# A change to a kernel

A Trainium2 kernel in raw Bass. Each change is traced through the code before it is run; then its result is given, and at the end why.

## The inputs

From the reference program:

~~~python
D_MODEL = 2048
BATCH = 1
SEQ = 256
DEPTH = 1
HEAD_DIM = 128
A_HEADS = 12
DILATED_PATTERNS = ((128, 1), (512, 4), (2048, 16))
B_HEADS = 8
M_HEADS = 4
M_HEAD_DIM = 256
MEM_LEN = 256
A_WIDTH = A_HEADS * HEAD_DIM
B_WIDTH = B_HEADS * HEAD_DIM
M_WIDTH = M_HEADS * M_HEAD_DIM
N_BRANCH = 3
BLK = 128
REL_BUCKETS = 32
REL_MAX_DIST = 2048
EPS = 1e-6
IN_WIDTHS = (A_WIDTH, A_WIDTH, A_WIDTH, A_WIDTH,
             B_WIDTH, B_WIDTH, B_WIDTH, B_WIDTH, B_HEADS,
             M_WIDTH, M_WIDTH, N_BRANCH * D_MODEL)
IN_COLS = 4 * A_WIDTH + 4 * B_WIDTH + B_HEADS + 2 * M_WIDTH + N_BRANCH * D_MODEL
kernel_name = "hybrid_gated_dilated_fox_memory_block"
_drawn_inputs = setup_inputs
def setup_inputs(seed: int = 0) -> dict:
    key = jax.random.key(seed)
    ks = jax.random.split(key, 20)
    f32 = jnp.float32
    def gain(k, shape):
        return 1.0 + 0.02 * jax.random.normal(k, shape, f32)
    return {
        "x": jax.random.normal(ks[0], (BATCH, SEQ, D_MODEL), f32),
        "mem": jax.random.normal(ks[1], (BATCH, MEM_LEN, D_MODEL), f32),
        "norm_g": gain(ks[2], (DEPTH, D_MODEL)),
        "mem_norm_g": gain(ks[3], (DEPTH, D_MODEL)),
        "w_in": jax.random.normal(ks[4], (DEPTH, D_MODEL, IN_COLS), f32) * D_MODEL ** -0.5,
        "b_forget": jnp.linspace(2.0, 6.0, B_HEADS, dtype=f32)[None]
                    + 0.1 * jax.random.normal(ks[5], (DEPTH, B_HEADS), f32),
        "b_gate": 0.02 * jax.random.normal(ks[6], (DEPTH, N_BRANCH, D_MODEL), f32),
        "rel_bias": 0.1 * jax.random.normal(ks[7], (REL_BUCKETS, A_HEADS), f32),
        "q_norm_a": gain(ks[8], (DEPTH, HEAD_DIM)),
        "k_norm_a": gain(ks[9], (DEPTH, HEAD_DIM)),
        "q_norm_b": gain(ks[10], (DEPTH, HEAD_DIM)),
        "k_norm_b": gain(ks[11], (DEPTH, HEAD_DIM)),
        "q_norm_m": gain(ks[12], (DEPTH, M_HEAD_DIM)),
        "k_norm_m": gain(ks[13], (DEPTH, M_HEAD_DIM)),
        "w_mem_kv": jax.random.normal(ks[14], (DEPTH, D_MODEL, 2 * M_WIDTH), f32) * D_MODEL ** -0.5,
        "w_proj_a": jax.random.normal(ks[15], (DEPTH, A_WIDTH, D_MODEL), f32) * A_WIDTH ** -0.5,
        "w_proj_b": jax.random.normal(ks[16], (DEPTH, B_WIDTH, D_MODEL), f32) * B_WIDTH ** -0.5,
        "w_proj_m": jax.random.normal(ks[17], (DEPTH, M_WIDTH, D_MODEL), f32) * M_WIDTH ** -0.5,
        "w_out": jax.random.normal(ks[18], (DEPTH, D_MODEL, D_MODEL), f32) * D_MODEL ** -0.5,
    }
def setup_inputs(seed=0):
    import zlib
    import numpy as np
    out = dict(_drawn_inputs(seed))
    spreads = {}
    factors = {'norm_g': 8.0,
     'mem_norm_g': 8.0,
     'b_gate': 8.0,
     'rel_bias': 8.0,
     'q_norm_a': 8.0,
     'k_norm_a': 8.0,
     'q_norm_b': 8.0,
     'k_norm_b': 8.0,
     'q_norm_m': 8.0,
     'k_norm_m': 8.0}
    for name, (base, spread) in spreads.items():
        noise = np.random.default_rng([zlib.crc32(name.encode()), seed]).standard_normal(out[name].shape)
        drawn = base * np.exp(spread * noise) if base else spread * noise
        out[name] = __import__('jax').numpy.asarray(drawn.astype(out[name].dtype))
    for name, factor in factors.items():
        out[name] = (out[name] * factor).astype(out[name].dtype)
    return out
~~~

## The kernel

This version passes the check below. Parts that the changes do not touch are left out, as marked.

~~~python
import math
import numpy as np
import concourse.bass as bass
from concourse import mybir
from concourse.alu_op_type import AluOpType as ALU
F32 = mybir.dt.float32
F32R = mybir.dt.float32r
ACT = mybir.ActivationFunctionType
AX = mybir.AxisListType
P = 128
D = 2048
S = 256
TT = S // P
KT = D // P
CW = 512
A_HEADS, B_HEADS, M_HEADS, HD, MD = 12, 8, 4, 128, 256
AW, BW, MW = A_HEADS * HD, B_HEADS * HD, M_HEADS * MD
B0 = 4 * AW
F0 = B0 + 4 * BW
M0 = F0 + B_HEADS
# ... lines 21 to 27 left out
UK = 2
RING = 4
CU = KT // UK
BODY_U = 4 * CU
PROJ_K = (MW // P, AW // P, BW // P)
MERGE_U = 3 * CU + sum(PROJ_K) // UK
M_GROUPS = MW // CW
A_GROUPS = AW // CW
B_GROUPS = BW // CW
AB_GROUPS = A_GROUPS + B_GROUPS
GROUPS = M_GROUPS + AB_GROUPS
NCH = D // CW
OZ_M, OZ_A, OZ_B = 0, PROJ_K[0], PROJ_K[0] + PROJ_K[1]
SEG = 3 * P
S_SCORES = 1
S_PV = 14
U_Z = (2, 3)
U_LOGITS = (3, 5)
U_PROBS = (4, 6)
U_OZ = (17, 18)
U_SQ = (10, 18)
U_NORM = (13, 21)
U_TURN = (15, 23)
# ... lines 51 to 54 left out
L_TURN = (11, 15)
U_PROBT = 9
U_PCOPY = 14
L_PROBT = 8
L_OZT = 13
L_MERGEDT = 6
U_OZT = 19
U_SPLIT = (26, 27)
# ... lines 63 to 74 stand in the diff
    def sb(name, shape, dt=F32):
        return nc.alloc_sbuf_tensor(name, shape, dt)
    hT = [sb("hT_hi", [P, KT, S], F32R), sb("hT_lo", [P, KT, S], F32R)]
    mT = [sb("mT_hi", [P, KT, S], F32R), sb("mT_lo", [P, KT, S], F32R)]
# ... lines 79 to 82 left out
    group = sb("group", [P, 8 * 1024])
    def part(at, n):
        return group[:, at:at + n]
    qT = part(0, 1024).rearrange("p (t b s) -> p t b s", t=TT, b=4)
    kT = part(1024, 1024).rearrange("p (i t b s) -> p t b i s", i=4, t=TT, b=4)
    v_sb = part(2048, 1024).rearrange("p (t c) -> p t c", t=TT)
    silz = part(3072, 1024).rearrange("p (t c) -> p t c", t=TT)
    qn = part(4096, 1024).rearrange("p (t c) -> p t c", t=TT)
# ... lines 91 to 93 left out
    squares32 = part(5120 + 4 * SEG, 1024)
    prob_blocks = {"m": 4 * TT, "ab": 4 * 3}
# ... lines 96 to 101 stand in the diff
    x_sb = part(2 * D, 2 * D).rearrange("p (t d) -> p t d", t=TT)
    mem_sb = part(0, 2 * D).rearrange("p (t c) -> p t c", t=TT)
    waste = part(3 * D, D)
    fbT = part(5120, S)[0:2 * B_HEADS]
    cT = part(5120, S)[0:B_HEADS]
    gates = [part(at, 1024).rearrange("p (t c) -> p t c", t=TT) for at in (4096, 1024, 2048)]
    merged, product = silz, qn
    gate_b = part(5120 + 4 * SEG, 3 * CW).rearrange("p (i c) -> p i c", i=3)
    res = [part(0, 1024), part(1024, 1024), part(5120, 1024), part(5120 + 4 * SEG, 1024)]
    res = [r.rearrange("p (t c) -> p t c", t=TT) for r in res]
    cst = sb("cst", [P, P + S + S])
    ident = cst[:, 0:P]
# ... lines 114 to 126 left out
    ccol = sb("ccol", [P, TT, B_HEADS])
    half = sb("half", [P, 8])
# ... lines 129 to 134 stand in the diff
    hrx = sb("hrx", [P, TT])
    ss = sb("ss", [P, 8])
# ... lines 137 to 142 left out
    rden = sb("rden", [P, 8])
    rel_dram = nc.dram_tensor("rel_by_distance", (A_HEADS, SEG), F32, kind="Internal").ap()
# ... lines 145 to 150 stand in the diff
    side = [nc.alloc_psum_tensor(f"side{i}", [P, CW], F32) for i in range(4)]
    x_banks = side + acc[1] + side[0:2]
# ... lines 153 to 158 left out
    g_in, mem_in = sem("g_in"), [sem(f"mem_in{i}") for i in range(2)]
    ident_in, cst_in = sem("ident_in"), sem("cst_in")
    small_in, wf_in = sem("small_in"), sem("wf_in")
    hi_done, lo_done, unit_used = sem("hi_done"), sem("lo_done"), sem("unit_used")
    tail_done = sem("tail_done")
    chunk_taken = sem("chunk_taken")
    scores_done, logits_done, probs_done = sem("scores_done"), sem("logits_done"), sem("probs_done")
    probT_copied, pv_done = sem("probT_copied"), sem("pv_done")
    inv_done, rden_done, oz_done = sem("inv_done"), sem("rden_done"), sem("oz_done")
    oz_turned, oz_out, oz_in = sem("oz_turned"), sem("oz_out"), sem("oz_in")
    oz_hi, oz_lo = sem("oz_hi"), sem("oz_lo")
    m_turned, m_out, m_in = sem("m_turned"), sem("m_out"), sem("m_in")
    squares, sums, means, roots = sem("squares"), sem("sums"), sem("means"), sem("roots")
    turned, turn_out = sem("turned"), sem("turn_out")
    prob_turned, prob_out, prob_in = sem("prob_turned"), sem("prob_out"), sem("prob_in")
    qT_in, kT_in, q_scaled = sem("qT_in"), sem("kT_in"), sem("q_scaled")
# ... lines 175 to 177 left out
    mixed, mergedT_done, m_hi, m_lo = sem("mixed"), sem("mergedT_done"), sem("m_hi"), sem("m_lo")
# ... lines 179 to 185 stand in the diff
    out_v = out.rearrange("b (t p) d -> (b p) t d", p=P)
    x_c = x.rearrange("b (t p) d -> (b p) t d", p=P)
    w_in_v = w_in.rearrange("l (k p) n -> (l p) k n", p=P)
    w_kv_v = w_mem_kv.rearrange("l (k p) n -> (l p) k n", p=P)
    w_pa = w_proj_a.rearrange("l (k p) n -> (l p) k n", p=P)
    w_pb = w_proj_b.rearrange("l (k p) n -> (l p) k n", p=P)
    w_pm = w_proj_m.rearrange("l (k p) n -> (l p) k n", p=P)
# ... lines 193 to 203 stand in the diff
    with block as block:
        @block.sync
        def _(sp):
            sp.dma_start(ident, consts[:, 0:P]).then_inc(ident_in, 16)
            sp.dma_start(gx_rows, norm_g.rearrange("l (k p) -> (l k) p", p=P)).then_inc(g_in, 16)
            def load(view, col, k, slot):
                sp.dma_start(raw[:, slot], view[:, k:k + LK, bass.ds(col, CW)]).then_inc(load_in[slot], 16)
            def mem_half(i):
                cols = slice(i * D // 2, (i + 1) * D // 2)
                sp.dma_start(mem_sb[:, :, cols], mem_v[:, :, cols]).then_inc(mem_in[i], 16)
            def sp_x(b):
                sp.dma_start(x_sb[:, :, x_cols(b)], x_v[:, :, x_cols(b)]).then_inc(x_in[b], 16)
            def loads(chunks, u0, before, beside=None):
                i = 0
                for view, col, tiles in chunks:
                    for k in range(0, tiles, LK):
# ... lines 220 to 224 left out
                        if before is None and i == 0:
# ... lines 226 to 228 left out
                            sp.dma_start(raw[:, 0, UK:], view[:, UK:LK, bass.ds(col, CW)]).then_inc(load_in[0], 16)
# ... lines 230 to 236 left out
                        else:
# ... lines 238 to 302 stand in the diff
                        oz_turn(g - 1, i)
                loads([(w, c, KT) for w, c in body_chunks(kind, b)], u0, before, beside)
# ... lines 305 to 329 left out
        def _(pool):
            pool.memset(half[:], -0.5).then_inc(pre["half"], 1)
            pool.wait_ge(pre["half"], 1)
            pool.memset(rel[32:33, :], 1.0).then_inc(pre["rel"], 1)
# ... lines 334 to 343 stand in the diff
            with pool.Fori(2 * M_GROUPS, 2 * GROUPS) as i:
# ... lines 345 to 347 left out
        def _(act):
            def hi(u0, s, lc, before=BODY_U):
# ... lines 350 to 387 left out
            def gather_bias(g, piece):
                c0, n, d0 = ((0, 2 * P, 0), (P, P, 2 * P))[piece]
                src = bass.AP(rel_dram.tensor, g * 4 * SEG + P - 1 + c0, [[SEG, 4], [-1, P], [1, n]])
                act.dma_start(bias_dram[g, :, :, d0:d0 + n].rearrange("p h c -> h p c"), src).then_inc(bias_out, 16)
            def beside_first(s):
                for i, (u, c0, n) in enumerate(U_SUMX[0]):
                    if s == u:
# ... lines 395 to 417 stand in the diff
                if s == 17:
                    act.wait_ge(pre["vneg"], 1)
                    act.activation(ls[3][:], ls[2][:], ACT.Exp).then_inc(pre["e"], 1)
                if s == 15:
                    act.wait_ge(pre["dvec"], 1)
                    act.activation(dvec, side[2][0:A_HEADS, 0:SEG], ACT.Copy).then_inc(pre["dvec_sb"], 1)
# ... lines 424 to 432 left out
                if s == 25:
                    act.wait_ge(pre["crow_sb"], 1)
# ... lines 435 to 441 stand in the diff
                if s == U_FORGET[1]:
                    keep_forget(0)
            def keep_forget(i):
# ... lines 445 to 451 stand in the diff
                    act.wait_ge(pre["rootx"], 1)
# ... lines 453 to 463 stand in the diff
            def scale_q(kind, g):
# ... lines 465 to 472 stand in the diff
                blocks = part(0, 1024).rearrange("p (n i s) -> p n i s", i=4, s=32)
                if kind == "m":
                    for i in range(2):
                        o = act.activation(blocks[:, i::2], landed[:, i::2], ACT.Copy,
                                           scale=gq[:, AB_GROUPS + i:AB_GROUPS + i + 1])
# ... lines 478 to 480 left out
                o.then_inc(q_scaled, 1)
            def exps(kind, a, step):
                act.wait_ge(logits_done, 2 * a + step + 1)
                if kind == "m":
                    if a > 0:
                        act.wait_ge(pv_done, 2 * a)
                        act.wait_ge(oz_out, 64 * a)
                    else:
                        act.wait_ge(forget_out, 16 * B_GROUPS)
                    for t in range(TT):
                        i = 2 * step + t
                        o = act.activation(probs_m[:, step, t], side[step][:, t * S:(t + 1) * S], ACT.Exp,
                                           bias=rmin[:, i:i + 1], scale=-1.0, accum_out=den[:, i:i + 1])
                else:
                    for h in (2 * step, 2 * step + 1):
                        for i, c0, n in ((2 * h, 0, 2 * P), (2 * h + 1, 2 * P, P)):
                            o = act.activation(probs[:, h, c0:c0 + n], probs[:, h, c0:c0 + n], ACT.Exp,
                                               bias=rmin[:, i:i + 1], scale=-1.0, accum_out=den[:, i:i + 1])
                o.then_inc(probs_done, 1)
            def split_oz(k0, a, t):
                act.wait_ge(oz_in, 16 * a + 16)
                act.wait_ge(pre["fb"], 1)
# ... lines 503 to 512 stand in the diff
                    if attn is None and s < CU:
                        tokens_hi(s)
                    hi(u0, s, lc)
# ... lines 516 to 522 stand in the diff
                        if s == 0:
                            keep_forget(1)
                        for i in range(1, A_GROUPS):
                            if s in U_GATHER_LATER[i - 1]:
# ... lines 527 to 533 stand in the diff
                    if attn is not None and kind == "ab" and s == U_BIAS:
                        act.wait_ge(turn_out, 64 * (2 * g + 2))
# ... lines 536 to 609 left out
        def _(dve):
# ... lines 611 to 620 left out
            def chain(name, n, ins):
                ins.then_inc(pre[name], 1)
                dve.wait_ge(pre[name], n)
# ... lines 624 to 636 left out
            def norm_sums(g, norm, kind):
# ... lines 638 to 641 left out
                dve.wait_ge(sums, norm + 1)
                dve.tensor_scalar(ms[:, 0:2 * heads], ss[:, 0:2 * heads], 1.0 / dim, EPS, ALU.mult, ALU.add)\
                   .then_inc(means, 1)
            def normalise(kind, norm, w, t):
                heads, dim = (4, HD) if kind == "ab" else (2, MD)
                dve.wait_ge(roots, norm + 1)
                if fixed(norm, 1):
                    dve.wait_ge(pre["rootm"], 1)
# ... lines 650 to 668 stand in the diff
                dve.scalar_tensor_tensor(silz[:, t], silz[:, t], 1.0, acc[1][t][:], ALU.add, ALU.mult)\
                   .then_inc(chunk_taken, 1)
            def logits(kind, a, step):
                dve.wait_ge(scores_done, 2 * a + step + 1)
                if kind == "m":
                    dve.tensor_reduce(rmin[:, 2 * step:2 * step + 2], side[step][:].rearrange("p (t c) -> p t c", t=TT),
                                      AX.X, ALU.min).then_inc(logits_done, 1)
                    return
                dve.wait_ge(bias_in, 16 * (a - M_GROUPS) + 16)
                dve.wait_ge(pv_done, 2 * a)
                dve.wait_ge(oz_out, 64 * a)
# ... lines 680 to 686 left out
            def turn_probs(kind, a):
# ... lines 688 to 695 stand in the diff
                dve.wait_ge(prob_in, 16 * a + 16)
                dve.tensor_copy(prob_flat[kind].rearrange("p (n i s) -> p n i s", i=4, s=32),
                                prob_squares[kind].rearrange("p (i n s) -> p n i s", i=4, s=32))\
                   .then_inc(probT_copied, 2)
            def half_inverse(kind, a):
# ... lines 701 to 704 left out
                for t in range(TT):
                    first = t if kind == "m" else 1 - t
# ... lines 707 to 725 left out
            def turn_oz(a):
                dve.wait_ge(oz_done, 2 * a + 2)
                if not fixed(a, 0):
                    dve.wait_ge(oz_out, 64 * a)
                dve.transpose(oz_squares.rearrange("p (j n s) -> p n j s", j=4, s=32),
                              silz.rearrange("p t (b j s) -> p (t b) j s", b=4, j=4)).then_inc(oz_turned, 1)
            def split_oz(k0, a, t):
                dve.wait_ge(oz_hi, 2 * a + t + 1)
# ... lines 734 to 752 stand in the diff
                    hh = 4 * i + h
# ... lines 754 to 762 left out
            def beside_first(s):
# ... lines 764 to 766 left out
                if s == 8:
                    dve.wait_ge(pre["sumx0"], 3)
                    dve.wait_ge(pre["sumx1"], 3)
                    dve.reduce_sum(ssx[:, 0:2], sqx[:], AX.X).then_inc(pre["sumx"], 1)
# ... lines 771 to 774 left out
                    for i in range(AB_GROUPS):
                        c = 0 if i < A_GROUPS else 2
                        dve.scalar_tensor_tensor(gq[:, i:i + 1], gains[:, c:c + 1], -HD ** -0.5,
                                                 gains[:, c + 1:c + 2], ALU.mult, ALU.mult)
# ... lines 779 to 785 stand in the diff
                    dve.wait_ge(pre["rootx"], 1)
                    dve.tensor_scalar(hrx[:], rsx[:, 0:2], 0.5, None, ALU.mult).then_inc(pre["halfx"], 1)
# ... lines 788 to 803 stand in the diff
                if s == 16:
                    dve.wait_ge(pre["fb"], 1)
                    both = side[1][:, 0:TT * 2 * B_HEADS].rearrange("p (t w h) -> p t w h", t=TT, w=2)
# ... lines 807 to 829 left out
                if s == 23:
                    dve.wait_ge(pre["ccol"], 1)
                    dve.tensor_copy(ccol[:].rearrange("p t h -> p (t h)"), side[0][:, 0:TT * B_HEADS])\
                       .then_inc(pre["ccol_sb"], 1)
                    dve.tensor_copy(cT, side[1][0:B_HEADS, 0:S]).then_inc(pre["crow_sb"], 1)
                if s in U_FORGET:
                    i = U_FORGET.index(s)
                    dve.wait_ge(pre[f"crow_in{i}"], 16)
# ... lines 838 to 843 stand in the diff
                    if attn is None and s < CU:
                        tokens_lo(s)
                    lo(u0, s)
                    if s == 9 and kind == "ab":
                        dve.wait_ge(q_scaled, g)
                        dve.wait_ge(pre["gains"], 1)
                        dve.tensor_copy(gcur[:], gq[:, bass.ds(b, 1)]).then_inc(gains_set, 1)
                    if attn is None:
                        beside_first(s)
# ... lines 853 to 878 stand in the diff
            body("m", 0, None)
# ... lines 880 to 884 left out
            c0 = 4 * GROUPS
            def mix_last(n, t, c):
                dve.wait_ge(unit_used, m0 + n * MERGE_U + MERGE_U)
# ... lines 888 to 975 left out
        def _(pe):
# ... lines 977 to 1004 left out
            def scores(kind, a, step):
# ... lines 1006 to 1016 left out
                else:
                    for h in (2 * step, 2 * step + 1):
                        pe.matmul(side[h][:, 0:S], qT[:, 1, h], kT[:, :, h], start=True, stop=True)
                        o = pe.matmul(side[h][:, S:SEG], qT[:, 0, h], kT[:, 0, h], start=True, stop=True)
# ... lines 1021 to 1027 stand in the diff
                        for k in range(TT):
                            o = pe.matmul(bank[:, t * MD:(t + 1) * MD], probs_m[:, step, t, k * P:(k + 1) * P],
                                          v_sb[:, k, step * MD:(step + 1) * MD], start=k == 0, stop=k == 1)
                else:
                    for j in range(2):
# ... lines 1033 to 1038 left out
                        o = pe.matmul(bank[:, j * S:j * S + P], probs[:, h, 2 * P:], v_sb[:, 0, cols],
# ... lines 1040 to 1049 stand in the diff
                pe.wait_ge(x_in[b], 16)
                for j in range(X_COLS[b] // 256, X_COLS[b + 1] // 256):
                    if j >= 6:
                        pe.wait_ge(pre["x_lo"], 2 * (j - 5))
# ... lines 1054 to 1065 left out
            pe.transpose(acc[0][1][:, KT:2 * KT], gm_rows, ident[0:KT, 0:KT]).then_inc(pre["gxT"], 1)
            keep_clock(4)
            tokens_T(0)
            keep_clock(10)
# ... lines 1070 to 1088 stand in the diff
                                  skip_group_check=True)
                        o = pe.matmul(side[0][0:B_HEADS, 0:S], wf_hi[:, k], hT[1][:, k], start=False,
                                      stop=k == KT - 1, skip_group_check=True)
                    o.then_inc(pre["fbT"], 1)
# ... lines 1093 to 1113 left out
            def body(kind, g, attn):
                u0 = g * BODY_U
                for s in range(BODY_U):
# ... lines 1117 to 1119 left out
                    else:
                        attention(*attn, s)
# ... lines 1122 to 1131 stand in the diff
            body("ab", 2, ("m", 1, OZ_M + 4))
# ... lines 1133 to 1135 left out
            c0 = 4 * GROUPS
# ... lines 1137 to 1205 left out
~~~

## The check

Each version is built for the chip and then run in the instruction-level simulator with its race detector on. The run must end, and the outputs must be finite and agree with the reference within bounds. A version can fail by a data race, a semaphore race, a deadlock, NaN or inf, wrong values, a read of memory that it has not written, or a refusal by the build. The simulator fills memory that was never written with NaN and refuses most reads of bytes that still belong to an earlier tile.

## Change 1, to the kernel above

~~~diff
--- before.py
+++ after.py
@@ -63,12 +63,21 @@
 U_MERGEDT = 4
 U_MERGED_SPLIT = (13, 14)
 U_V = (27, 28)
+U_MEMT = ((8, 9), (10, 12))
+U_SUMM = ((8, 10), (9, 11))
 U_GATHER = (18, 21)
 U_GATHER_LATER = ((8, 11), (13, 16))
 def last_use(slot, n):
     return max(x for x in range(n) if x % RING == slot)
 def fixed(n, value):
     return isinstance(n, int) and n == value
+def chunk_of(g, name):
+    order = "qzkv" if fixed(g, 0) else "qkvz"
+    return order.index(name)
+def later_k(g, w):
+    return CU if fixed(g, 0) and w else 0
+def late(a, n):
+    return n if fixed(a, 0) else 0
 def hybrid_block(nc, x, mem, norm_g, mem_norm_g, w_in, b_forget, b_gate, rel_bias,
                  q_norm_a, k_norm_a, q_norm_b, k_norm_b, q_norm_m, k_norm_m,
                  w_mem_kv, w_proj_a, w_proj_b, w_proj_m, w_out, consts, onehot, out):
@@ -96,6 +105,11 @@
     prob_flat = {k: part(5120, n * P) for k, n in prob_blocks.items()}
     prob_squares = {k: part(5120 + 4 * SEG, n * P) for k, n in prob_blocks.items()}
     prob_blocks["last"], prob_flat["last"], prob_squares["last"] = 4 * 3, prob_flat["ab"], part(0, 4 * SEG)
+    prob_blocks["first"], prob_flat["first"] = prob_blocks["m"], prob_flat["m"]
+    prob_squares["first"] = part(0, 1024)
+    k_squares = part(1024, 1024)
+    mem_squares = [[part(at, 1024) for at in ats] for ats in ((5120, 6144), (7168, 5120))]
+    mem_landed = [[part(at, 1024) for at in ats] for ats in ((0, 1024), (2048, 5120))]
     oz_squares = part(5120, 1024)
     oz_landed = part(3 * 1024, 1024).rearrange("p (i t b s) -> p t b i s", i=4, t=TT, b=4)
     gx_rows, gm_rows = part(0, P)[0:KT], part(P, P)[0:KT]
@@ -129,6 +143,7 @@
     gx = sb("gx", [P, KT])
     gm = sb("gm", [P, KT])
     sqx = sb("sqx", [P, TT, 3])
+    sqm = sb("sqm", [P, TT, 4])
     ssx = sb("ssx", [P, 4])
     msx = sb("msx", [P, 4])
     rsx = sb("rsx", [P, 4])
@@ -145,6 +160,8 @@
     crow_dram = nc.dram_tensor("forget_sums", (B_HEADS, S), F32, kind="Internal").ap()
     bias_dram = nc.dram_tensor("bias_tiles", (AB_GROUPS, P, 4, SEG), F32, kind="Internal").ap()
     turn_dram = [nc.dram_tensor(f"turned_{n}", (P, 4, 256), F32, kind="Internal").ap() for n in ("q", "k", "oz")]
+    mem_dram = [[nc.dram_tensor(f"turned_mem{i}{t}", (P, 4, 256), F32, kind="Internal").ap() for t in range(TT)]
+                for i in range(2)]
     prob_dram = {k: nc.dram_tensor("turned_probs_" + k, (P, 4, n * 32), F32, kind="Internal").ap()
                  for k, n in prob_blocks.items()}
     acc = [[nc.alloc_psum_tensor(f"acc{c}{t}", [P, CW], F32) for t in range(TT)] for c in range(2)]
@@ -179,7 +196,7 @@
     res_in, out_sem = sem("res_in"), sem("out_sem")
     pre = {n: sem("pre_" + n) for n in (
         "half rel gains gxT gx sumx0 sumx1 sumx meanx rootx halfx xT x_hi x_lo wf_hi wf_lo dvec dvec_sb dvec_out w_hi w_lo "
-        "summ meanm rootm mTp mT_hi mT_lo "
+        "summ summed meanm rootm mem_turned mem_out00 mem_out01 mem_out10 mem_out11 mem_back00 mem_back01 mem_back10 mem_back11 mT_hi mT_lo "
         "fbT fbT_sb fb vb v0 v1 vneg e u ln log1p lf ccol ccol_sb crow_sb crow_out crow_in0 crow_in1 fbias").split()}
     x_v = x.rearrange("b (t p) d -> (b p) t d", p=P)
     mem_v = mem.rearrange("b (t p) d -> (b p) t d", p=P)
@@ -193,11 +210,20 @@
     w_o = w_out.rearrange("l (k p) n -> (l p) k n", p=P)
     def body_chunks(kind, b):
         if kind == "m":
-            return [(w_in_v[:, :, M0:], b * CW), (w_kv_v, b * CW), (w_kv_v[:, :, MW:], b * CW),
-                    (w_in_v[:, :, M0 + MW:], b * CW)]
+            views = {"q": w_in_v[:, :, M0:], "k": w_kv_v, "v": w_kv_v[:, :, MW:], "z": w_in_v[:, :, M0 + MW:]}
+            return [(views[c], b * CW) for c in ("qzkv" if b == 0 else "qkvz")]
         if kind == "a":
             return [(w_in_v[:, :, i * AW:], b * CW) for i in range(4)]
         return [(w_in_v[:, :, B0 + i * BW - A_GROUPS * CW:], b * CW) for i in range(4)]
+    def spread(queue, dram, tile, signal):
+        for i in range(4):
+            rows = slice(32 * i, 32 * i + 32)
+            queue.dma_start(dram[:, i].rearrange("(j p) n -> p j n", j=4),
+                            tile[rows].rearrange("p (j n) -> p j n", j=4)).then_inc(signal, 16)
+    def gather(queue, tile, dram, signal):
+        queue.dma_start(tile, dram.rearrange("p i n -> p (i n)")).then_inc(signal, 16)
+    def mem_blocks(k, t):
+        return mem_landed[k // 8][t].rearrange("p (i b s) -> p b i s", i=4, b=8)[:, k % 8]
     def x_cols(b):
         return slice(X_COLS[b], X_COLS[b + 1])
     block = nc.Block()
@@ -238,65 +264,61 @@
                             load(view, col, k, slot)
                         if before is None and i == 2:
                             sp_x(4)
-                        if before is None and i == 3:
+                        if before is None and i == 4:
                             sp.wait_ge(pre["gx"], 1)
                             mem_half(0)
-                        if before is None and i == 4:
+                        if before is None and i == 5:
                             mem_half(1)
                             sp.dma_start(cst[:, P:], consts[:, P:]).then_inc(cst_in, 16)
                         if beside is not None:
                             beside(i)
                         i += 1
-            def spread(dram, tile, signal):
-                for i in range(4):
-                    rows = slice(32 * i, 32 * i + 32)
-                    sp.dma_start(dram[:, i].rearrange("(j p) n -> p j n", j=4),
-                                 tile[rows].rearrange("p (j n) -> p j n", j=4)).then_inc(signal, 16)
-            def gather(tile, dram, signal):
-                sp.dma_start(tile, dram.rearrange("p i n -> p (i n)")).then_inc(signal, 16)
             def turn_write(norm, w):
                 sp.wait_ge(turned, norm + 1)
-                spread(turn_dram[w], squares32, turn_out)
+                spread(sp, turn_dram[w], k_squares if fixed(norm, 1) else squares32, turn_out)
             def turn_read(g, norm, w):
                 sp.wait_ge(turn_out, 64 * norm + 64)
                 if w and fixed(g, 0):
-                    sp.wait_ge(pre["mTp"], 8)
-                    sp.wait_ge(pre["summ"], TT)
+                    sp.wait_ge(pre["mem_turned"], 4)
+                    sp.wait_ge(pre["summ"], 8)
                 elif w:
                     sp.wait_ge(scores_done, 2 * g)
-                gather((squares32, part(1024, 1024))[w], turn_dram[w], (qT_in, kT_in)[w])
+                gather(sp, (squares32, part(1024, 1024))[w], turn_dram[w], (qT_in, kT_in)[w])
             def prob_turn(kind, a, i):
-                if i == L_PROBT:
+                if i == L_PROBT + late(a, 2):
                     sp.wait_ge(prob_turned, a + 1)
-                    spread(prob_dram[kind], prob_squares[kind], prob_out)
-                if i == L_PROBT + 1:
+                    spread(sp, prob_dram[kind], prob_squares[kind], prob_out)
+                if i == L_PROBT + late(a, 2) + 1:
                     sp.wait_ge(prob_out, 64 * a + 64)
-                    gather(prob_squares[kind], prob_dram[kind], prob_in)
+                    gather(sp, prob_squares[kind], prob_dram[kind], prob_in)
             def oz_turn(a, i):
-                if i == L_OZT:
+                if i == L_OZT + late(a, 1):
                     sp.wait_ge(oz_turned, a + 1)
-                    spread(turn_dram[2], oz_squares, oz_out)
-                if i == L_OZT + 1:
+                    spread(sp, turn_dram[2], oz_squares, oz_out)
+                if i == L_OZT + late(a, 1) + 1:
                     sp.wait_ge(oz_out, 64 * a + 64)
-                    gather(part(3 * 1024, 1024), turn_dram[2], oz_in)
+                    gather(sp, part(3 * 1024, 1024), turn_dram[2], oz_in)
             def merged_turn(n, i):
                 if i == L_MERGEDT:
                     sp.wait_ge(m_turned, n + 1)
-                    spread(turn_dram[2], oz_squares, m_out)
+                    spread(sp, turn_dram[2], oz_squares, m_out)
                 if i == L_MERGEDT + 1:
                     sp.wait_ge(m_out, 64 * n + 64)
-                    gather(part(3 * 1024, 1024), turn_dram[2], m_in)
+                    gather(sp, part(3 * 1024, 1024), turn_dram[2], m_in)
             def before_ab(g):
                 return isinstance(g, int) and g <= M_GROUPS
             def body(kind, g, b, u0, before):
                 def beside(i):
                     if not fixed(g, 0):
-                        prob_turn("m" if before_ab(g) else "ab", g - 1, i)
+                        prob_turn("first" if fixed(g, 1) else "m" if before_ab(g) else "ab", g - 1, i)
+                    if fixed(g, 1) and i == L_TURN[0] - 8:
+                        turn_write(1, 1)
+                        turn_read(0, 1, 1)
                     if i == L_TURN[0]:
                         turn_write(2 * g, 0)
                     if i == L_TURN[0] + 1:
                         turn_read(g, 2 * g, 0)
-                    if i == L_TURN[1]:
+                    if i == L_TURN[1] and not fixed(g, 0):
                         turn_write(2 * g + 1, 1)
                         turn_read(g, 2 * g + 1, 1)
                     if not fixed(g, 0):
@@ -334,10 +356,27 @@
             pool.wait_ge(pre["rel"], 1)
             pool.wait_ge(pre["meanx"], 1)
             pool.tensor_tensor(rsx[:, 0:2], msx[:, 0:2], half[:, 0:2], ALU.pow).then_inc(pre["rootx"], 1)
+            def mem_write(i, t):
+                pool.wait_ge(pre["mem_turned"], 2 * i + t + 1)
+                spread(pool, mem_dram[i][t], mem_squares[i][t], pre[f"mem_out{i}{t}"])
+            def mem_read(i, t):
+                pool.wait_ge(pre[f"mem_out{i}{t}"], 64)
+                if i == 0 or t == 0:
+                    pool.wait_ge(pre["mem_turned"], 3)
+                    pool.wait_ge(pre["summ"], 8)
+                gather(pool, mem_landed[i][t], mem_dram[i][t], pre[f"mem_back{i}{t}"])
+            mem_write(0, 0)
+            mem_write(0, 1)
+            mem_write(1, 0)
+            mem_read(0, 0)
+            mem_read(0, 1)
             for i in range(2 * M_GROUPS):
                 pool.wait_ge(means, i + 1)
                 pool.tensor_tensor(rs[:, 0:4], ms[:, 0:4], half[:, 0:4], ALU.pow).then_inc(roots, 1)
                 if i == 0:
+                    mem_write(1, 1)
+                    mem_read(1, 0)
+                    mem_read(1, 1)
                     pool.wait_ge(pre["meanm"], 1)
                     pool.wait_ge(pre["rootx"], 1)
                     pool.tensor_tensor(rsx[:, 2:4], msx[:, 2:4], half[:, 0:2], ALU.pow).then_inc(pre["rootm"], 1)
@@ -395,23 +434,31 @@
                         act.wait_ge(pre["xT"], (c0 + n) // 256)
                         xr = x_sb[:, 0, c0:c0 + n]
                         act.activation(xr, xr, ACT.Square, accum_out=sqx[:, 0, i:i + 1]).then_inc(pre["sumx0"], 1)
-                if s in (13, 14):
-                    t = s - 13
-                    act.wait_ge(*(pre["summ"], t) if t else (pre["sumx1"], 3))
-                    act.activation(waste, mem_sb[:, t], ACT.Square, accum_out=ssx[:, 2 + t:3 + t])\
-                       .then_inc(pre["summ"], 1)
+                for t in range(TT):
+                    for i in range(2):
+                        if s == U_SUMM[t][i]:
+                            act.wait_ge(mem_in[i], 16)
+                            act.wait_ge(pre["x_lo"], KT)
+                            for c in (2 * i, 2 * i + 1):
+                                n = (U_SUMM[t][i] - 8) * 2 + c % 2
+                                if n > 1:
+                                    act.wait_ge(pre["summ"], n - 1)
+                                act.activation(side[2 + c % 2][:], mem_sb[:, t, c * CW:c * CW + CW], ACT.Square,
+                                               accum_out=sqm[:, t, c:c + 1]).then_inc(pre["summ"], 1)
                 if s == 1:
                     with nc.allow_non_contiguous_dma(reason="eight columns, once"):
                         act.dma_start(wf[:], w_in_v[:, :, F0:F0 + B_HEADS]).then_inc(wf_in, 16)
-                for r in range(2):
-                    for j in range(4):
-                        if s == 8 + 3 * r + j // 2:
-                            act.wait_ge(pre["mTp"], 4 * r + j + 1)
-                            for i in range(2):
-                                k = 8 * r + 2 * j + i
-                                o = act.activation(mT[0][:, k], side[j][:, i * S:(i + 1) * S], ACT.Copy,
-                                                   scale=gm[:, k:k + 1])
-                            o.then_inc(pre["mT_hi"], 1)
+                if s in range(2 * CU - 2, 3 * CU - 2):
+                    j = s - 2 * CU + 2
+                    for t in range(TT):
+                        act.wait_ge(pre[f"mem_back{j // 4}{t}"], 16)
+                    for k in range(2 * j, 2 * j + 2):
+                        for t in range(TT):
+                            hi = mT[0][:, k, t * P:t * P + P].rearrange("p (i s) -> p i s", i=4)
+                            o = act.activation(hi, mem_blocks(k, t), ACT.Copy, scale=gm[:, k:k + 1])
+                    o.then_inc(pre["mT_hi"], 1)
+                if s in (2 * CU + 2, 2 * CU + 3):
+                    z_post(0, s - 2 * CU - 2)
                 if s == 9:
                     act.wait_ge(wf_in, 16)
                     act.activation(wf_hi, wf[:], ACT.Copy).then_inc(pre["wf_hi"], 1)
@@ -435,7 +482,7 @@
                     act.dma_start(crow_dram, cT).then_inc(pre["crow_out"], 16)
                 if s in U_CROW:
                     i = U_CROW.index(s)
-                    act.wait_ge(*((turn_out, 64 * 2) if i else (pre["crow_out"], 16)))
+                    act.wait_ge(*((q_scaled, 1) if i else (pre["crow_out"], 16)))
                     rows = crow_dram[4 * i:4 * i + 4].rearrange("(o h) c -> o h c", o=1)
                     act.dma_start((probs, bias)[i][:, :, 0:S], rows.to_broadcast([P, 4, S]))\
                        .then_inc(pre[f"crow_in{i}"], 16)
@@ -445,7 +492,7 @@
                 act.wait_ge(pre["fbias"], 2 * i + 2)
                 act.dma_start(bias_dram[A_GROUPS + i], (probs, bias)[i]).then_inc(forget_out, 16)
             def square(kind, w, c, norm, t):
-                act.wait_ge(unit_used, CU * c + CU)
+                act.wait_ge(unit_used, CU * (c + fixed(norm, 1)) + CU)
                 if fixed(norm, 1):
                     act.wait_ge(pre["rootm"], 1)
                 if fixed(norm, 0):
@@ -453,11 +500,13 @@
                 else:
                     act.wait_ge(turned, norm)
                 r = t + (TT if kind == "m" and w else 0)
-                act.activation(qn[:, t], acc[w][t][:], ACT.Square, scale=rsx[:, r:r + 1]).then_inc(squares, 1)
+                act.activation(qn[:, t], acc[0 if fixed(norm, 1) else w][t][:], ACT.Square, scale=rsx[:, r:r + 1]).then_inc(squares, 1)
             def z_post(g, t):
-                act.wait_ge(unit_used, BODY_U * g + BODY_U)
+                act.wait_ge(unit_used, BODY_U * g + CU * chunk_of(g, "z") + CU)
                 if fixed(g, 0):
                     act.wait_ge(pre["halfx"], 1)
+                    act.wait_ge(pre["mem_turned"], 4)
+                    act.wait_ge(pre["summ"], 8)
                 else:
                     act.wait_ge(oz_lo, 2 * g)
                 act.activation(silz[:, t], acc[1][t][:], ACT.Tanh, scale=hrx[:, t:t + 1]).then_inc(z_tanh, 1)
@@ -465,8 +514,8 @@
                 act.wait_ge(qT_in, 16 * g + 16)
                 act.wait_ge(pre["gains"], 1)
                 if fixed(g, 0):
-                    act.wait_ge(pre["mTp"], 8)
-                    act.wait_ge(pre["summ"], TT)
+                    act.wait_ge(pre["mem_turned"], 4)
+                    act.wait_ge(pre["summ"], 8)
                 else:
                     act.wait_ge(scores_done, 2 * g)
                 landed = squares32.rearrange("p (i n s) -> p n i s", i=4, s=32)
@@ -503,10 +552,10 @@
                 dst = ozT[0][:, bass.ds(k0, 4), t * P:(t + 1) * P].rearrange("p b (i s) -> p b i s", i=4)
                 act.activation(dst, oz_landed[:, t], ACT.Copy).then_inc(oz_hi, 1)
             def attention(kind, a, k0, s):
-                if s in U_PROBS:
-                    exps(kind, a, U_PROBS.index(s))
-                if s in U_SPLIT:
-                    split_oz(k0, a, U_SPLIT.index(s))
+                if s - late(a, 4) in U_PROBS:
+                    exps(kind, a, U_PROBS.index(s - late(a, 4)))
+                if s - late(a, 3) in U_SPLIT:
+                    split_oz(k0, a, U_SPLIT.index(s - late(a, 3)))
             def body(kind, g, b, lc, attn):
                 u0 = g * BODY_U
                 for s in range(BODY_U):
@@ -516,7 +565,7 @@
                     if attn is None:
                         beside_first(s)
                     else:
-                        if s in U_Z:
+                        if s in U_Z and not fixed(attn[1], 0):
                             z_post(attn[1], U_Z.index(s))
                         attention(*attn, s)
                     if kind == "m" and attn is not None:
@@ -527,7 +576,7 @@
                                 gather_bias(i, U_GATHER_LATER[i - 1].index(s))
                     for w in range(2):
                         for t in range(TT):
-                            if s == U_SQ[w] + t:
+                            if s == U_SQ[w] + t + later_k(g, w):
                                 square(kind, w, 4 * g + w, 2 * g + w, t)
                     if s == U_SCALE:
                         scale_q(kind, g)
@@ -650,19 +699,21 @@
                 r = rs[:, t * heads:(t + 1) * heads].rearrange("p (h o) -> p h o", o=1).to_broadcast([P, heads, dim])
                 x = t + (TT if kind == "m" and w else 0)
                 dve.scalar_tensor_tensor(qn[:, t].rearrange("p (h d) -> p h d", d=dim),
-                                         acc[w][t][:].rearrange("p (h d) -> p h d", d=dim), rsx[:, x:x + 1], r,
+                                         acc[0 if fixed(norm, 1) else w][t][:].rearrange("p (h d) -> p h d", d=dim), rsx[:, x:x + 1], r,
                                          ALU.mult, ALU.mult).then_inc(chunk_taken, 1)
             def turn(g, norm, w):
-                dve.wait_ge(chunk_taken, 8 * g + 2 * w + 2)
-                if fixed(g, 0):
-                    dve.wait_ge(pre["summ"], TT)
+                dve.wait_ge(chunk_taken, 8 * g + 2 * chunk_of(g, "qk"[w]) + 2)
+                if fixed(norm, 0):
+                    dve.wait_ge(pre["mem_out01"], 64)
+                    dve.wait_ge(pre["mem_out10"], 64)
                 elif fixed(g, 1):
                     dve.wait_ge(forget_out, 16 * B_GROUPS)
                 if not fixed(norm, 0):
                     dve.wait_ge(turn_out, 64 * norm)
                 if w:
                     dve.wait_ge(q_scaled, g + 1)
-                dve.transpose(squares32.rearrange("p (j n s) -> p n j s", j=4, s=32),
+                dst = k_squares if fixed(norm, 1) else squares32
+                dve.transpose(dst.rearrange("p (j n s) -> p n j s", j=4, s=32),
                               qn.rearrange("p t (b j s) -> p (t b) j s", b=4, j=4)).then_inc(turned, 1)
             def silu(g, t):
                 dve.wait_ge(z_tanh, 2 * g + t + 1)
@@ -688,8 +739,8 @@
                 dve.wait_ge(probs_done, 2 * a + 2)
                 if fixed(a, 0):
                     dve.wait_ge(forget_out, 16 * B_GROUPS)
-                elif fixed(a, GROUPS - 1):
-                    dve.wait_ge(scores_done, 2 * GROUPS)
+                if fixed(a, 0) or fixed(a, GROUPS - 1):
+                    dve.wait_ge(scores_done, 2 * a + 2)
                 dve.transpose(prob_squares[kind].rearrange("p (j n s) -> p n j s", j=4, s=32),
                               prob_flat[kind].rearrange("p (n j s) -> p n j s", j=4, s=32)).then_inc(prob_turned, 1)
             def order_probs(kind, a):
@@ -734,19 +785,21 @@
                 hi, lo = (o[:, bass.ds(k0, 4), t * P:(t + 1) * P].rearrange("p b (i s) -> p b i s", i=4) for o in ozT)
                 dve.tensor_tensor(lo, oz_landed[:, t], hi.bitcast(F32), ALU.subtract).then_inc(oz_lo, 1)
             def attention(kind, a, k0, s):
+                where = "first" if fixed(a, 0) else "last" if fixed(a, GROUPS - 1) else kind
+                if s - late(a, 3) in U_SPLIT:
+                    split_oz(k0, a, U_SPLIT.index(s - late(a, 3)))
+                s -= late(a, 4)
                 if s in U_LOGITS:
                     logits(kind, a, U_LOGITS.index(s))
                 if s == U_PROBT:
-                    turn_probs("last" if fixed(a, GROUPS - 1) else kind, a)
+                    turn_probs(where, a)
                 if s == U_PCOPY:
-                    order_probs("last" if fixed(a, GROUPS - 1) else kind, a)
+                    order_probs(where, a)
                     half_inverse(kind, a)
                 if s in U_OZ:
                     gate_output(kind, a, U_OZ.index(s))
                 if s == U_OZT:
                     turn_oz(a)
-                if s in U_SPLIT:
-                    split_oz(k0, a, U_SPLIT.index(s))
             def forget_bias(i):
                 tile = (probs, bias)[i]
                 for h in range(4):
@@ -779,7 +832,8 @@
                     dve.scalar_tensor_tensor(gq[:, AB_GROUPS:], gains[:, 4:6], -MD ** -0.5, gains[:, 6:8],
                                              ALU.mult, ALU.mult).then_inc(pre["gains"], 1)
                 if s == 15:
-                    dve.wait_ge(pre["summ"], TT)
+                    dve.wait_ge(pre["summ"], 8)
+                    chain("summed", 1, dve.reduce_sum(ssx[:, 2:4], sqm[:], AX.X))
                     dve.tensor_scalar(msx[:, 2:4], ssx[:, 2:4], 1.0 / D, EPS, ALU.mult, ALU.add)\
                        .then_inc(pre["meanm"], 1)
                 if s == 13:
@@ -788,16 +842,27 @@
                 if s == 9:
                     dve.wait_ge(pre["wf_hi"], 1)
                     dve.tensor_tensor(wf_lo, wf[:], wf_hi.bitcast(F32), ALU.subtract).then_inc(pre["wf_lo"], 1)
-                for r in range(2):
-                    for j in range(4):
-                        if s == 8 + 3 * r + j // 2:
-                            dve.wait_ge(pre["mT_hi"], 4 * r + j + 1)
-                            for i in range(2):
-                                k = 8 * r + 2 * j + i
-                                o = dve.scalar_tensor_tensor(mT[1][:, k], side[j][:, i * S:(i + 1) * S],
-                                                             gm[:, k:k + 1], mT[0][:, k].bitcast(F32),
-                                                             ALU.mult, ALU.subtract)
-                            o.then_inc(pre["mT_lo"], 1)
+                for i in range(2):
+                    for t in range(TT):
+                        if s == U_MEMT[i][t]:
+                            dve.wait_ge(mem_in[i], 16)
+                            if i == t == 1:
+                                dve.wait_ge(pre["mem_out00"], 64)
+                            src = mem_sb[:, t, i * D // 2:(i + 1) * D // 2]
+                            dve.transpose(mem_squares[i][t].rearrange("p (j n s) -> p n j s", j=4, s=32),
+                                          src.rearrange("p (n j s) -> p n j s", j=4, s=32))\
+                               .then_inc(pre["mem_turned"], 1)
+                if s in range(2 * CU - 2, 3 * CU - 2):
+                    j = s - 2 * CU + 2
+                    dve.wait_ge(pre["mT_hi"], j + 1)
+                    for k in range(2 * j, 2 * j + 2):
+                        for t in range(TT):
+                            hi, lo = (m[:, k, t * P:t * P + P].rearrange("p (i s) -> p i s", i=4) for m in mT)
+                            o = dve.scalar_tensor_tensor(lo, mem_blocks(k, t), gm[:, k:k + 1], hi.bitcast(F32),
+                                                         ALU.mult, ALU.subtract)
+                    o.then_inc(pre["mT_lo"], 1)
+                if s in (2 * CU + 3, 2 * CU + 4):
+                    silu(0, s - 2 * CU - 3)
                 if s == 14:
                     dve.wait_ge(pre["fbT"], 1)
                     dve.tensor_copy(fbT, side[0][0:2 * B_HEADS, 0:S]).then_inc(pre["fbT_sb"], 1)
@@ -838,6 +903,17 @@
                     dve.wait_ge(pre["ccol_sb"], 1)
                     dve.wait_ge(cst_in, 16)
                     forget_bias(i)
+            def take_v(kind, g, t):
+                c = chunk_of(g, "v")
+                dve.wait_ge(unit_used, BODY_U * g + CU * c + CU)
+                if fixed(g, 0):
+                    dve.wait_ge(pre["summ"], 8)
+                    dve.wait_ge(pre["mem_turned"], 4)
+                else:
+                    dve.wait_ge(pv_done, 2 * g)
+                r = t + (TT if kind == "m" else 0)
+                dve.tensor_scalar(v_sb[:, t], acc[c % 2][t][:], rsx[:, r:r + 1], None, ALU.mult)\
+                   .then_inc(chunk_taken, 1)
             def body(kind, g, attn, b=None):
                 u0 = g * BODY_U
                 for s in range(BODY_U):
@@ -853,26 +929,21 @@
                     else:
                         for t in range(TT):
                             if s == U_Z[t] + 1:
-                                silu(attn[1], t)
+                                if fixed(attn[1], 0):
+                                    take_v(kind, 0, t)
+                                else:
+                                    silu(attn[1], t)
                         attention(*attn, s)
                     for w in range(2):
-                        if s == U_SQ[w] + 1:
+                        if s == U_SQ[w] + 1 + later_k(g, w):
                             norm_sums(g, 2 * g + w, kind)
                         for t in range(TT):
-                            if s == U_NORM[w] + t:
+                            if s == U_NORM[w] + t + later_k(g, w):
                                 normalise(kind, 2 * g + w, w, t)
-                        if s == U_TURN[w]:
+                        if s == U_TURN[w] + later_k(g, w):
                             turn(g, 2 * g + w, w)
-                    if s in U_V:
-                        t = U_V.index(s)
-                        dve.wait_ge(unit_used, u0 + 3 * CU)
-                        if attn is not None:
-                            dve.wait_ge(pv_done, 2 * g)
-                        else:
-                            dve.wait_ge(pre["summ"], TT)
-                        r = t + (TT if kind == "m" else 0)
-                        dve.tensor_scalar(v_sb[:, t], acc[0][t][:], rsx[:, r:r + 1], None, ALU.mult)\
-                           .then_inc(chunk_taken, 1)
+                    if s in U_V and not fixed(g, 0):
+                        take_v(kind, g, U_V.index(s))
             dve.wait_ge(pre["gxT"], 1)
             dve.tensor_copy(gx[:], acc[0][1][:, 0:KT])
             dve.tensor_copy(gm[:], acc[0][1][:, KT:2 * KT]).then_inc(pre["gx"], 1)
@@ -1021,7 +1092,7 @@
                 o.then_inc(scores_done, 1)
             def pv(kind, a, step):
                 pe.wait_ge(probT_copied, 2 * a + step + 1)
-                pe.wait_ge(chunk_taken, 8 * a + 6)
+                pe.wait_ge(chunk_taken, 8 * a + 2 * chunk_of(a, "v") + 2)
                 bank = side[step]
                 if kind == "m":
                     for t in range(TT):
@@ -1040,10 +1111,10 @@
                                       start=True, stop=True)
                 o.then_inc(pv_done, 1)
             def attention(kind, a, k0, s):
-                if s == S_SCORES:
+                if s == S_SCORES + late(a, 4):
                     scores(kind, a, 0)
                     scores(kind, a, 1)
-                if s == S_PV:
+                if s == S_PV + late(a, 4):
                     pv(kind, a, 0)
                     pv(kind, a, 1)
             def tokens_T(b):
@@ -1070,19 +1141,7 @@
             def beside_first(s):
                 if s in U_X:
                     tokens_T(U_X.index(s))
-                if s in (7, 10):
-                    r = (7, 10).index(s)
-                    pe.wait_ge(mem_in[r], 16)
-                    pe.wait_ge(*((pre["mT_lo"], 4) if r else (pre["x_lo"], KT)))
-                    for k in range(8 * r, 8 * r + 8):
-                        bank = side[(k % 8) // 2]
-                        for t in range(TT):
-                            c0 = (k % 2) * S + t * P
-                            o = pe.transpose(bank[:, c0:c0 + P], mem_sb[:, t, k * P:(k + 1) * P], ident)
-                        if k % 2:
-                            o.then_inc(pre["mTp"], 1)
                 if s == 12:
-                    pe.wait_ge(pre["mT_lo"], 8)
                     pe.wait_ge(pre["wf_lo"], 1)
                     for k in range(KT):
                         pe.matmul(side[0][0:2 * B_HEADS, 0:S], wf_both[:, k], hT[0][:, k], start=k == 0, stop=False,
@@ -1122,10 +1181,10 @@
                     if s % CU == 0 and (attn is not None or w >= 2):
                         chunk_free(4 * g + w)
                     x_pair = hT
-                    if kind == "m" and w in (1, 2):
+                    if kind == "m" and w in (chunk_of(g, "k"), chunk_of(g, "v")):
                         x_pair = mT
-                        if attn is None and s < 2 * CU:
-                            pe.wait_ge(pre["mT_lo"], s - CU + 1)
+                        if attn is None and w == 2:
+                            pe.wait_ge(pre["mT_lo"], s - 2 * CU + 1)
                     unit(u0, s, x_pair, UK * (s % CU), acc[w % 2], s % CU == 0, s % CU == CU - 1)
             body("m", 0, None)
             body("m", 1, ("m", 0, OZ_M))
~~~

### Trace

1. Hunks in order.
   - Constants: adds `U_MEMT`, `U_SUMM`, `chunk_of`, `later_k`, `late`.
   - Buffers: adds `k_squares`, `mem_squares`, `mem_landed` and "first" probs in `group`, plus `sqm` and `mem_dram`.
   - `pre`: `mTp` goes; `summed`, `mem_turned`, `mem_out..` and `mem_back..` come.
   - Chunk order for g=0 becomes q, z, k, v. `spread` and `gather` now take a queue.
   - SP: mem loads go one slot later, the first k turn moves to body 1, and prob/oz turns move for a=0.
   - Pool: four mem spreads and gathers around the first `roots`.
   - ACT: mem squares into `side[2]` and `side[3]`, mT_hi from `mem_landed`, z_post at s=18,19, changed waits.
   - DVE: mem transposes, mT_lo, silu at s=19,20, `take_v`, moved k work.
   - PE: mem transposes go, attention 0 runs 4 later, mT waits move to w=2.

2. Map of `group` in columns. `qT` is 0–1023, `kT` 1024–2047, `v_sb` 2048–3071, `silz` 3072–4095, `qn` 4096–5119, and `squares32` 6656–7679 (5120+1536). `mem_sb` is 0–4095 and `x_sb` 4096–8191. `mem_squares[0][0]` is 5120–6143, `[0][1]` 6144–7167, `[1][0]` 7168–8191, `[1][1]` 5120–6143 again. `mem_landed[0]` is 0–1023 and 1024–2047; `mem_landed[1]` is 2048–3071 and 5120–6143. The unchanged `fbT = part(5120, S)[0:2 * B_HEADS]` is 5120–5375 on partitions 0–15. `cT` starts there too.

3. Do the first transposes overwrite live x? At s=8 DVE first passes `wait_ge(pre["sumx0"], 3)` and `pre["sumx1"], 3`. The ACT squares waited on `xT` up to `(c0 + n) // 256`, so the PE reads of x precede them. The t=1 squaring is not fully printed. The visible half holds.

4. Shared slot 5120 between `[0][0]` and `[1][1]`: at s=12 DVE has `if i == t == 1: dve.wait_ge(pre["mem_out00"], 64)`. All four spread DMAs post 16 each, so 64 is their full completion. Closed.

5. Gathers over `mem_sb`. `mem_read(0, 0)` and `mem_read(0, 1)` write columns 0–2047, which is token tile 0. Its readers are transposes (0,0) and (1,0), at s=8 and 10, so `mem_turned` 3 covers them; `summ` 8 covers the squares. `mem_read(1, 0)` writes tile 1, and the earlier `mem_write(1, 1)` waited for `mem_turned` 2+1+1=4. Closed.

6. `summ` counting: U_SUMM gives s=8 (t0,i0) n=0,1; s=9 (t1,i0) n=2,3; s=10 n=4,5; s=11 n=6,7. Each bank reuse waits `n - 1`, so n=2 waits 1 and n=7 waits 6. That sequence is consistent, and the total is 8. `sqm` [P,2,4] reduced on X gives [P,2]; legal.

7. Can Pool block the first norm? It waits `mem_turned` 3 (DVE s=10) and `summ` 8 (ACT s=11), then `means` 1 (DVE s=11). DVE needs `roots` 1 only at s=13, and its s=12 wait on `mem_out00` is met by a Pool DMA issued earlier. `meanm` comes at DVE s=15, after Pool has signalled root 1. No cycle appears.

8. What happens to 5120–6143 after s=12? DVE transposes `mem_squares[1][1]` there and raises `mem_turned` to 4. Pool, inside `if i == 0`, runs `mem_write(1, 1)`: four DMAs read all 128 partitions of 5120–6143 and signal `mem_out11`. Partitions 0–15, columns 5120–5375, belong to the first of them.
   At s=14 DVE runs `dve.wait_ge(pre["fbT"], 1)` and `dve.tensor_copy(fbT, side[0][0:2 * B_HEADS, 0:S])`. This writes exactly those partitions and columns.

9. Does any chain place the DMA before that copy? DVE waits from s=12 to 14, besides `mem_in[1]` and `rootx`, which do not order it:
   - `mem_out00` concerns the older contents.
   - `roots` 1 in `normalise` is incremented before Pool issues `mem_write(1, 1)`.
   - `mT_hi` 1 at s=14 needs `mem_back00` and `mem_back01`, both from DMAs issued before it.
   - `pre["fbT"]` comes from PE at s=12, which waits on `wf_lo`. The former `pe.wait_ge(pre["mT_lo"], 8)` is gone, and nothing about `mem_out11` replaces it.
   - The ring waits in `lo` concern weights, and `turn` at s=15 waits, of the `mem_out` counts, only `mem_out01` and `mem_out10`, after the copy.
   The only waiter of `mem_out11` is Pool's `mem_read(1, 1)`. The DMA read and the DVE write are therefore unordered. The Trainium skill's DMA page gives the completion semaphore as the ordering an author has, and DVE never waits for it here.

10. The other side of the same bytes: `mem_read(1, 1)` gathers into 5120–6143. Its guard `if i == 0 or t == 0` is false, so it waits only `mem_out11` 64. It waits neither `fbT_sb` nor `fb`. Hence this write is also unordered with DVE's write of `fbT`, and with PE's later read of it for the forget logits. On one schedule the forget row is replaced by memory values; on another the landed block for k=8..15, t=1 holds forget logits. ACT waits `mem_back11` only from j=4 (s=18), too late to protect `fbT` at s=14.

11. Correction on `cT`: its write at s=23 follows DVE's own last mT_lo at s=21, and that waited `mT_hi` 8. So `cT` is safe; the fault concerns `fbT` only.

12. Scaled q into columns 0–1023: `scale_q` now waits `mem_turned` 4 and `summ` 8, while DVE reads `mem_landed[0][0]` up to s=17. `U_SCALE` is left out, so whether PE progress orders them is not settled.

13. `turn` at s=15 writes 6656–7679, over squares [0][1] and [1][0]; the `mem_out01` and `mem_out10` waits at 64 close it. The k turn into 1024–2047 in body 1 follows the last mT_lo in DVE order. PE at w=2 waits `mT_lo` s−15: 1 at s=16, 4 at s=19, 8 at s=23, matching two k tiles per step.

14. Forecast. No wait cycle or illegal operand is visible, and space does not grow beyond small `sqm`. The fault met first is the unordered overlap at columns 5120–5375: DMA read and gather write of the [1][1] block against `fbT`. It needs no particular timing for a race detector, since no semaphore chain joins the two. Wrong values could follow from it, but the race is expected to be reported first.

Verdict before the run: it fails with a data race (chance of passing: 7 in 100).

### Result

The version failed with a data race.

~~~text
RaceCondition: Single-core race (core 0)
WRITE(group) without proper synchronization with prior op READ(group) that updates pre_mem_out11 to 16, but this WRITE only waited on pre_mem_out11 >= 0. The prior op is SDMA packets on SWDGE queue 0 (qPoolDynamic) engines 0,1,2,3,4,5,6,7,8,9,10,11,12,13,14,15 (#14 on engine 0).
Prior Instruction I-887 :  PL DMACopy wait:S[pre_mem_turned]>=4 out=[dt.float32@turned_mem11_set:[[1024, 32], [32768, 4], [1, 256]]] in=[dt.float32@group_set+5120:[[8192, 32], [256, 4], [1, 256]]] queue=qPoolDynamic mode=Copy oob_is_err=True cce_op=AluOpType.bypass single_packet=False ant_dge_precooked=False  update:S[pre_mem_out11]+=16
Current Instruction I-2429 : DVE TensorCopy wait:S[pre_fbT]>=1 out=[dt.float32@group_set+5120:[[8192, 16], [1, 256]]] in=[dt.float32@side0_set:[[512, 16], [1, 256]]]  update:S[pre_fbT_sb]++1
~~~

## Trying a fix

Steps 8 to 10 found it: I-887 reads `group_set+5120`, and DVE's I-2429 writes `fbT` there with `pre_mem_out11 >= 0`. Moving `fbT` to columns 3840–4095 also clears the gather; `z_post` then also waits for `fb`. Step 12's open overwrite gets an `mT_lo` wait.

~~~diff
--- before.py
+++ after.py
@@ -117,5 +117,5 @@
     mem_sb = part(0, 2 * D).rearrange("p (t c) -> p t c", t=TT)
     waste = part(3 * D, D)
-    fbT = part(5120, S)[0:2 * B_HEADS]
+    fbT = part(4 * 1024 - S, S)[0:2 * B_HEADS]
     cT = part(5120, S)[0:B_HEADS]
     gates = [part(at, 1024).rearrange("p (t c) -> p t c", t=TT) for at in (4096, 1024, 2048)]
@@ -506,4 +506,5 @@
                 if fixed(g, 0):
                     act.wait_ge(pre["halfx"], 1)
+                    act.wait_ge(pre["fb"], 1)
                     act.wait_ge(pre["mem_turned"], 4)
                     act.wait_ge(pre["summ"], 8)
@@ -515,4 +516,5 @@
                 act.wait_ge(pre["gains"], 1)
                 if fixed(g, 0):
+                    act.wait_ge(pre["mT_lo"], 4)
                     act.wait_ge(pre["mem_turned"], 4)
                     act.wait_ge(pre["summ"], 8)
~~~

At s=14 columns 3840–4095 hold memory whose transpose is earlier in DVE order and whose squares precede `mT_hi` 1. The new `fb` wait holds the tanh until the forget row is read. `mT_lo` 4 comes at DVE s=17, likely before `U_SCALE`, so no cycle is expected. The remaining risk is a left-out alias or another race hidden behind the first. Chance of passing: 72 in 100.

The patched version failed with a data race.

~~~text
RaceCondition: Single-core race (core 0)
WRITE(group) without proper synchronization with prior op READ(group) which is DVE instruction #53, but this WRITE is only synchronized with DVE instructions through #51.
Prior Instruction I-2417 : DVE StreamTranspose wait:S[pre_mem_out00]>=64 out=[dt.float32@group_set+5120:[[8192, 128], [32, 8], [256, 4], [1, 32]]] in=[dt.float32@group_set+3072:[[8192, 128], [1, 1024]]]  update:S[pre_mem_turned]++1
Current Instruction I-2432 : DVE TensorCopy wait:S[pre_fbT]>=1 out=[dt.float32@group_set+3840:[[8192, 16], [1, 256]]] in=[dt.float32@side0_set:[[512, 16], [1, 256]]]  update:S[pre_fbT_sb]++1
~~~

### A second try, on top of the first

The first fault is gone: the message no longer names `pre_mem_out11`. The first patch fell short, because it relied on DVE program order at columns 3840–4095. I-2417, the (1,1) transpose, reads `group_set+3072` for 1024 columns as DVE instruction #53 and raises `pre_mem_turned` to 4. I-2432 writes `fbT` at 3840 with a wait on `pre_fbT` only, and the DVE is synchronized through #51. `mT_hi` 1 rests on Pool's wait for `mem_turned` 3, one transpose short. The repair waits for `mem_turned` 4 before the copy. The same slip likely stands at s=23: `cT` writes 5120–5375 while the eighth `mT_lo` group, at s=21, reads the block landed there. Trace step 11 called that safe by DVE order alone, so `mT_lo` 8 is waited there too.

~~~diff
--- before.py
+++ after.py
@@ -868,4 +868,5 @@
                 if s == 14:
                     dve.wait_ge(pre["fbT"], 1)
+                    dve.wait_ge(pre["mem_turned"], 4)
                     dve.tensor_copy(fbT, side[0][0:2 * B_HEADS, 0:S]).then_inc(pre["fbT_sb"], 1)
                 if s == 16:
@@ -897,4 +898,5 @@
                 if s == 23:
                     dve.wait_ge(pre["ccol"], 1)
+                    dve.wait_ge(pre["mT_lo"], 8)
                     dve.tensor_copy(ccol[:].rearrange("p t h -> p (t h)"), side[0][:, 0:TT * B_HEADS])\
                        .then_inc(pre["ccol_sb"], 1)
~~~

Both waits name counts raised by earlier DVE instructions, at s=12 and s=21, so neither can close a cycle. They order the two writes after the DVE's own reads of the same columns. The `fb` and `mT_lo` 4 waits of the first patch stay untested, and a further overlap of the same kind, or an alias in left-out lines, could still show. Chance of passing: 73 in 100.

The patched version passed the check.

The run confirms the patched version in the simulator, not on a chip. The patch cures the fault and keeps the whole change. No run tested the `mT_lo` 8 or `fb` wait alone; the `mT_lo` 4 wait rests on the left-out `U_SCALE`. The `mT_lo` 8 wait stands before the `ccol` copy, which does not need it. The printed lines show no other place to mend.

## Why change 1 failed

The deciding rule comes from the messages and from the Trainium skill: engines and DMAs are ordered by semaphores, and unsynchronised access to the same memory is a real hazard.

Before the change no mem block lay at column 5120: PE transposed mem straight into the side banks. A chip could send forget logits out inside the mem block, so it would be exposed too (not run).

The second message adds a rule of the check: the DVE's own earlier read also has to be covered by a count that the DVE has waited for, or by an explicit drain. Program order on the DVE's queue is not taken as enough. Whether a chip would meet this second fault, with other DVE instructions between the transpose at s=12 and the copy at s=14, was not run. The place to which `fbT` moves is still tile 1 of `mem_sb` until its transpose has been counted.

The trace in hindsight. The forecast was right. Steps 8 and 9 decided it: the same pair, the same bytes, and the first of four DMAs, all as in the message.

Step 11's "So `cT` is safe" rests, for the DVE's own reads, on DVE program order: the last mT_lo at s=21 before the write at s=23. The run of the first try refused that kind of argument at `fbT`, and the patched version waits for `mT_lo` 8 there. Whether the failing version would have raced at `cT` was not run.

Step 10's gather over `fbT` is real in the printed waits and was not reported first. The patched version lacks it, since `fbT` no longer overlaps 5120–6143. Step 10's "PE's later read" rests on left-out lines. Step 13 misplaces the k turn. The DVE's transpose into 1024–2047 comes in body 0 at s=31, since `U_TURN[1] + later_k(g, w)` is 23 + 8; only SP's DMAs for it stand in body 1. It still follows the last mT_lo at s=21, and it waits `chunk_taken` 6, whose last increment comes from the `normalise` at s=30.

Step 12's doubt about `U_SCALE` is met in the patched version by a wait for `mT_lo` 4 in `scale_q`.

To carry over. When a change gives new DMA-read staging blocks a place in a shared buffer, list every unchanged alias of those columns, such as `fbT`. For each writer of an alias, and for each reader too where a DMA or an engine writes the columns, find a chain of waits that orders the two accesses. If the DMA comes first, a sound start for the chain is its full completion count, waited for directly or through a count raised after such a wait; if it comes second, it is sound to let its issue wait until the other access has completed. When an alias is moved to cure a race, do the same for the earlier readers of its new place, those on the writer's own engine included.
